# A change to a kernel

A Trainium2 kernel in raw Bass. Each change is traced through the code before it is run; then its result is given, and at the end why.

## The inputs

From the reference program:

~~~python
D_MODEL = 1024
BATCH = 1
SEQ = 256
DEPTH = 2
CHUNK = 64
Q_BLOCK = 128
A_HEADS = 8
A_HEAD_DIM = 64
A_WIDTH = A_HEADS * A_HEAD_DIM
IDX_HEADS = 8
IDX_DIM = 64
TOPK_MAX = 256
B_WIDTH = 512
B_GROUPS = 8
SHORT_CONV = 3
C_WIDTH = 512
POOL_WINDOWS = (2, 4, 8, 16)
C_GROUPS = len(POOL_WINDOWS)
C_GROUP_DIM = C_WIDTH // C_GROUPS
D_HEADS = 8
D_NOPE = 64
D_ROPE = 32
D_V = 64
Q_LORA = 384
KV_LORA = 256
ROPE_BASE = 10000.0
D_FF = 2816
FFN_CONV = 3
LN_EPS = 1e-5
RMS_EPS = 1e-6
DN_ALPHA = (2 * DEPTH) ** 0.25
DN_BETA = (8 * DEPTH) ** -0.25
NEG = -1e30
EVEN_SIZES = (A_WIDTH, A_WIDTH, A_WIDTH, IDX_HEADS * IDX_DIM, IDX_DIM, IDX_HEADS,
              B_WIDTH, B_WIDTH, B_WIDTH)
EVEN_IN = sum(EVEN_SIZES)
EVEN_OUT = A_WIDTH + B_WIDTH
ODD_SIZES = (C_WIDTH, Q_LORA, KV_LORA, D_ROPE)
ODD_IN = sum(ODD_SIZES)
ODD_OUT = C_WIDTH + D_HEADS * D_V
N_EVEN = (DEPTH + 1) // 2
N_ODD = DEPTH // 2
DEPTH_2 = 1
HEAD_DIM = 64
N_HEADS_SB = 8
N_HEADS_FOX = 8
N_HEADS_MOBA = 8
def setup_inputs(seed=0):
    out = dict(first_inputs(seed))
    for name, value in second_inputs(seed + 1).items():
        if name != "x":
            out[name + "_2"] = value
    return out
def setup_inputs(seed=0):
    import zlib
    import numpy as np
    out = dict(_drawn_inputs(seed))
    spreads = {}
    factors = {'ada_b': 3.943,
     'ln_mix_g': 3.239,
     'ln_mix_b': 2.726,
     'ln_ffn_g': 3.396,
     'ln_ffn_b': 3.044,
     'q_norm_g': 8.0,
     'w_uq': 3.067,
     'kv_norm_g': 8.0,
     'norm_mix_2': 4.403,
     'norm_mlp_2': 9.459,
     'norm_final_2': 7.376}
    for name, (base, spread) in spreads.items():
        noise = np.random.default_rng([zlib.crc32(name.encode()), seed]).standard_normal(out[name].shape)
        drawn = base * np.exp(spread * noise) if base else spread * noise
        out[name] = __import__('jax').numpy.asarray(drawn.astype(out[name].dtype))
    for name, factor in factors.items():
        out[name] = (out[name] * factor).astype(out[name].dtype)
    return out
~~~

## The kernel

This version passes the check below. Parts that the changes do not touch are left out, as marked.

~~~python
from contextlib import ExitStack
import numpy as np
import concourse.bass as bass
from concourse import mybir
ALU = mybir.AluOpType
ACT = mybir.ActivationFunctionType
AX = mybir.AxisListType
F32 = mybir.dt.float32
F32R = mybir.dt.float32r
P = 128
S = 256
TT = S // P
D = 1024
KD = D // P
DH = 64
HEADS = 8
CHUNK = 64
TOPK = S // 4
D_FF = 2816
NB_FF = D_FF // P
# ... lines 21 to 38 left out
UC = 256
CHUNKW = KD * UC
AC = 512
MOD_BLOCKS = 6 * D // AC
# ... lines 43 to 73 left out
DSA, MLA, FOX, MOBA = range(4)
ATT_SET = {DSA: 0, MLA: 0, FOX: 0, MOBA: 1}
def build(nc, W, consts, out):
# ... lines 77 to 83 left out
    G_QKV = {DSA: [unit("qkv", ev_in, UC * j, UC, KD) for j in range(6)]}
    G_CX = []
# ... lines 86 to 88 left out
    G_BG = [unit("bg", ev_in, 2120 + UC * j, UC, KD) for j in range(2)]
    G_EO = [unit("ev_out", W["ev_w_out"][0], UC * j, UC, KD) for j in range(4)]
# ... lines 91 to 98 left out
    FFN_G0 = [ffn_units(0, W["ffn_w_up"][0], NB_FF, D_FF)]
# ... lines 100 to 103 left out
    def head_unit(name, src, h0, nh, c0, nc_, nkt):
        units.append(dict(name=name, width=nkt * nh * nc_, n=nh * nc_, nh=nh, hc=nc_, h0=h0, c0=c0, nkt=nkt,
                          src=src, kind="heads"))
# ... lines 107 to 114 left out
    G_QKV[FOX] = [unit("qkv", w2in, 1536 + UC * j, UC, KD) for j in range(6)]
    G_QKV[MOBA] = [unit("qkv", w2in, 3080 + UC * j, UC, KD) for j in range(6)]
# ... lines 117 to 129 left out
    turns = {}
    used, filled = [0] * 8, [0] * 8
    def turn(name, bank):
        filled[bank] += name[0] != "pv" and not (name[0] == "acc" and name[2] == 3)
        turns[name] = (bank, used[bank], filled[bank])
# ... lines 135 to 142 stand in the diff
    turn("stage", 6)
    turn(("modc", 0, 0), 7)
# ... lines 145 to 151 left out
    for h in range(HEADS):
        turn(("idx", h), h % 3)
    turn("wi", 6)
# ... lines 155 to 161 stand in the diff
    ffn_turns(0)
    turn(("modc", 1, 0), 6)
    ht_turns(2)
    for w in range(2):
        for half in range(2):
# ... lines 167 to 181 left out
    for st in range(HEADS + 2):
# ... lines 183 to 191 left out
    with ctx:
        def sb(name, shape, dt=F32):
            return ctx.enter_context(nc.sbuf_tensor(name, shape, dt))
        def sem(name):
            return ctx.enter_context(nc.semaphore(name))
# ... lines 197 to 199 left out
        rawd = [sb(f"raw_down{i}", [P, D]) for i in range(2)]
        down = sb("down", [P, 2, 2, D], F32R)
        accg = sb("accg", [P, 6 * D])
# ... lines 203 to 209 stand in the diff
        ada1 = sb("ada1", [P, CHUNKW])
        cst = sb("consts", [P, N_CONST])
        work = sb("work", [P, 3072])
        grow = sb("gate_rows", [P, 2, D])
        cols = sb("cols", [P, 512])
        small = sb("small", [P, 256])
# ... lines 216 to 225 stand in the diff
            return att[:, a, 1024:2048].rearrange("p (b t) -> p b t", b=4)
        def vv(a):
            return att[:, a, 2048:3072].rearrange("p (t n) -> p t n", t=TT)
# ... lines 229 to 231 left out
        stage = [work[:, P * i:P * (i + 1)] for i in range(4)]
# ... lines 233 to 242 left out
        cond = cols[:, 440:448]
# ... lines 244 to 283 left out
        krT = att[:, 1, 512:768]
        sq_scr = att[:, 1, 768:768 + Q_LORA]
        latn = att[:, 1, 1152:1152 + 1280].rearrange("p (t n) -> p t n", t=TT)
# ... lines 287 to 310 stand in the diff
        cg_ready, yb_hi = sem("cg_ready"), sem("yb_hi")
        tap_done, gate_done, silu_done, prod_done, act_hi, act_lo = (sem(n) for n in (
            "tap_done", "gate_done", "silu_done", "prod_done", "act_hi", "act_lo"))
        lat_sq, lat_norm, lat_hi, lat_lo = sem("lat_sq"), sem("lat_norm"), sem("lat_hi"), sem("lat_lo")
        pool_ready, pool_hi, pool_lo, rot_ready, pool_zero = (sem(n) for n in (
            "pool_ready", "pool_hi", "pool_lo", "rot_ready", "pool_zero"))
        f_log, c_ready = sem("f_log"), sem("c_ready")
        z_ready, soft_log, w_ready = sem("z_ready"), sem("soft_log"), sem("w_ready")
        gate_ready, mix_ready, mix_hi = sem("gate_ready"), sem("mix_ready"), sem("mix_hi")
# ... lines 320 to 324 left out
        def full(eng, name):
            b, _, k = turns[name]
            eng.wait_ge(bank_full[b], k)
            return bank[b]
        def evacuated(eng, name):
            b, k, _ = turns[name]
            eng.wait_ge(bank_free[b], k + 1)
        def free(name):
            return bank_free[turns[name][0]]
        def unit_full(eng, g):
            eng.wait_ge(bank_full[4 + g % 2], g // 2 + 1)
            return bank[4 + g % 2]
        def unit_evacuated(eng, g):
            eng.wait_ge(bank_free[4 + g % 2], g // 2 + 1)
        def unit_free(g):
            return bank_free[4 + g % 2]
        class Chain:
            def __init__(self, eng, semaphore):
                self.eng, self.sem, self.base, self.k = eng, semaphore, 0, 0
            def mark(self, ins):
                self.k += 1
                ins.then_inc(self.sem, 1)
                return self.k
            def need(self, k):
                self.eng.wait_ge(self.sem, self.base + k)
# ... lines 350 to 358 left out
        for a, fill in ((FOX, G_QKV[MOBA]), (MOBA, G_QKVS)):
            halves = [(g, part) for g in fill for part in range(2)]
            FILL[a] = {st: [halves[st + 1]] for st in range(HEADS + 2)}
            FILL[a][0] = halves[:2]
# ... lines 363 to 373 stand in the diff
        STAGED = [(stage[0][0:12, :], rows(W["ev_conv_w"][0])), (stage[0][12:16, :], rows(W["pool_scale"])),
                  (stage[0][16:19, :], rows(W["q_norm_g"])), (stage[0][19:21, :], rows(W["kv_norm_g"])),
                  (stage[0][21:29, :], rows(W["norm_mix_2"])), (stage[0][29:37, :], rows(W["norm_mlp_2"])),
# ... lines 377 to 379 left out
                  (bfor, W["b_forget_2"].rearrange("a n -> n a"))]
        for layer in range(2):
            for part in range(2):
# ... lines 383 to 389 stand in the diff
            def load_unit(g):
                u, s = units[g], g % 2
                if g >= 2:
                    sp_.wait_ge(lo_up, g - 1)
                if u["kind"] == "pair":
                    dst = raw[s][:, :].rearrange("p (t a n) -> p t a n", t=KD, a=2)
                    for a in range(2):
                        src = u["src"][:, u["c0"][a]:u["c0"][a] + P].rearrange("(t p) n -> p t n", p=P)
                        sp_.dma_start(dst[:, :, a, :], src).then_inc(raw_in[s], 16)
                elif u["kind"] == "heads":
                    nkt, n = u["nkt"], u["n"]
                    for lo, hi in ((0, 1), (1, nkt)):
                        for t in range(lo, hi):
                            dst = raw[s][:, t * n:(t + 1) * n].rearrange("p (h c) -> p h c", h=u["nh"])
                            src = u["src"][t * P:(t + 1) * P, u["h0"]:u["h0"] + u["nh"], u["c0"]:u["c0"] + u["hc"]]
                            sp_.dma_start(dst, src).then_inc(raw_in[s], 16)
                else:
                    nkt, n = u["nkt"], u["n"]
                    dst = raw[s][:, 0:nkt * n].rearrange("p (t n) -> p t n", t=nkt)
                    src = u["src"][:, u["c0"]:u["c0"] + n].rearrange("(t p) n -> p t n", p=P)
# ... lines 410 to 448 stand in the diff
                sp_.wait_ge(lo_up, b + (g0 - 1))
                if u["kind"] == "pair":
                    dst = raw[s][:, :].rearrange("p (t a n) -> p t a n", t=KD, a=2)
                    for a in range(2):
                        src = u["src"][:, bass.ds(b * P + a * D_FF, P)].rearrange("(t p) n -> p t n", p=P)
                        sp_.dma_start(dst[:, :, a, :], src).then_inc(raw_in[s], 16)
                else:
                    dst = raw[s][:, 0:KD * P].rearrange("p (t n) -> p t n", t=KD)
                    for a in range(2):
                        src = u["src"][a * 512:(a + 1) * 512, bass.ds(b * P, P)].rearrange("(t p) n -> p t n", p=P)
                        sp_.dma_start(dst[:, 4 * a:4 * a + 4, :], src).then_inc(raw_in[s], 16)
            def load_down(f, b, k):
                d0 = FFN_D0[f]
                if not (isinstance(b, int) and d0 + b < 2):
                    sp_.wait_ge(lo_dn, b + (d0 - 1))
# ... lines 464 to 470 stand in the diff
                load_down(f, 0, 0)
                with sp_.Fori(1, FFN_NB[f] // 2) as i:
                    for k in range(2):
                        load_up(f, 2 * i + k, i, k)
                        load_down(f, 2 * i + (k - 1), 1 - k)
                load_down(f, FFN_NB[f] - 1, 1)
# ... lines 477 to 483 stand in the diff
                load_unit(g)
            evacuated(sp_, ("modr", 1, 1, 1))
            sp_.dma_start(pool_w, W["pool_w"][0].rearrange("g c d -> c g d")).then_inc(pw_in, 16)
# ... lines 487 to 492 left out
            for tt in range(TT):
                sp_.wait_ge(row_ready, 13 + tt)
                sp_.dma_start(out[0, P * tt:P * (tt + 1), :], xn[:, tt, :]).then_inc(out_done, 16)
            sp_.wait_ge(out_done, 16 * TT)
# ... lines 497 to 502 left out
        def _(pool):
            def lo_unit(g):
# ... lines 505 to 508 left out
                nc.gpsimd.tensor_tensor(ul[g % 2][:, 0:w], raw[g % 2][:, 0:w], uh[g % 2][:, 0:w].bitcast(F32),
                                        ALU.subtract).then_inc(lo_up, 1)
            def lo_down(d):
                pool.wait_ge(hi_dn, d + 1)
                s = d % 2
                nc.gpsimd.tensor_tensor(down[:, s, 1, :], rawd[s][:, :], down[:, s, 0, :].bitcast(F32),
                                        ALU.subtract).then_inc(lo_dn, 1)
            def power(n, src, w, eps):
                pool.wait_ge(var_ready, n + 1)
                nc.gpsimd.tensor_scalar(rstd[:, 0:w], src, eps, None, ALU.add).then_inc(pool_chain, 1)
# ... lines 519 to 529 stand in the diff
                lo_down(d0)
                def body(i, k):
# ... lines 532 to 534 left out
                    nc.gpsimd.tensor_tensor(ul[s][:, 0:w], raw[s][:, 0:w], uh[s][:, 0:w].bitcast(F32),
                                            ALU.subtract).then_inc(lo_up, 1)
                    pool.wait_ge(hi_dn, b + (d0 + 2))
                    nc.gpsimd.tensor_tensor(down[:, 1 - k, 1, :], rawd[1 - k][:, :], down[:, 1 - k, 0, :].bitcast(F32),
                                            ALU.subtract).then_inc(lo_dn, 1)
# ... lines 540 to 578 left out
        def _(act):
            link = Chain(act, act_chain)
            def hi_unit(g):
# ... lines 582 to 587 left out
                nc.scalar.activation(uh[s][:, 0:w], raw[s][:, 0:w], ACT.Copy).then_inc(hi_up, 1)
            def hi_down(d):
# ... lines 590 to 592 left out
                    act.wait_ge(down_done, d - 1)
                nc.scalar.activation(down[:, s, 0, :], rawd[s][:, :], ACT.Copy).then_inc(hi_dn, 1)
# ... lines 595 to 603 stand in the diff
                                     ).then_inc(unit_free(g), 1)
                hi_unit(g + 2)
# ... lines 606 to 618 left out
            def evac_pt(a, h):
# ... lines 620 to 622 left out
                nc.scalar.activation(PT[h % 2], b[:, 0:384], ACT.Copy).then_inc(free(("tr", a, h)), 1)
            def out_high(a, p):
                act.wait_ge(pv_done, att_count(a, 2 * p + 1))
                b = bank[turns["pv", a, p][0]]
                nc.scalar.activation(ATT_OUT[a][0][:, p, :], b[:, 0:256], ACT.Copy).then_inc(o_hi, 1)
# ... lines 628 to 643 left out
            def ffn(f):
                g0, d0, nb = FFN_G0[f], FFN_D0[f], FFN_NB[f]
                w = units[g0]["width"]
                half = units[g0]["kind"] == "pair"
                act0 = sum(FFN_NB[:f])
                hi_down(d0)
                def body(i, k, fixed):
                    b, s = 2 * i + k, (g0 + k) % 2
                    prod = bank[6][:, S * k:S * (k + 1)]
                    def act_high():
                        nc.scalar.activation(acth[k], prod, ACT.Copy).then_inc(act_hi, 1)
                    act.wait_ge(bank_full[4 + s], i + ((g0 + k) // 2 + 1))
                    if half:
                        cw = conv_w[f]
                        nc.scalar.activation(fv[k], bank[4 + s][:, 0:256], ACT.Copy,
                                             scale=cw[:, bass.ds(b + 2 * 44, 1)])
                        nc.scalar.activation(fg[k], bank[4 + s][:, 256:512], ACT.Copy,
                                             scale=cw[:, bass.ds(b + (2 * 44 + 22), 1)]).then_inc(tap_done, 1)
                    else:
                        nc.scalar.activation(fv[k], bank[4 + s][:, 0:256], ACT.Relu).then_inc(tap_done, 1)
# ... lines 664 to 667 left out
                    else:
                        act.wait_ge(raw_in[s], i * 32 + (raw_need[g0 + k] + 32))
                        nc.scalar.activation(uh[s][:, 0:w], raw[s][:, 0:w], ACT.Copy).then_inc(hi_up, 1)
                    if half:
                        act.wait_ge(gate_done, b + (act0 + 1))
                        if not (fixed and act0 + b == 0):
# ... lines 674 to 680 stand in the diff
                        act.wait_ge(prod_done, b + (act0 + 1))
                        act_high()
# ... lines 683 to 685 left out
                    else:
                        act.wait_ge(rawd_in[1 - k], i * 16 + (16 * ((d0 + k + 1) // 2) + 16))
                        act.wait_ge(down_done, b + d0)
                        nc.scalar.activation(down[:, 1 - k, 0, :], rawd[1 - k][:, :], ACT.Copy).then_inc(hi_dn, 1)
# ... lines 690 to 696 left out
            act.dma_start(stage_c, W["c"].rearrange("a (b n) -> (a b) n", n=P)).then_inc(c_in, 16)
            i0, i1 = CONST_AT["ident"]
            act.dma_start(cst[:, i0:i1], consts[:, i0:i1]).then_inc(c_in, 16)
            for dst, src in STAGED:
                act.dma_start(dst, src).then_inc(stage_in, 16)
# ... lines 702 to 705 left out
            nc.scalar.activation(cond, b[:, 0:KD], ACT.Exp, scale=-1.0).then_inc(cond_exp, 1)
# ... lines 707 to 725 left out
            def cg(i, g):
# ... lines 727 to 729 left out
                nc.scalar.activation(cgb[i % 2], b[:, 0:256], ACT.Copy).then_inc(cg_ready, 1)
# ... lines 731 to 733 left out
            def gated(g):
                act.wait_ge(bg_ready, g - G_BG[0] + 1)
# ... lines 736 to 744 left out
            act.wait_ge(row_ready, 2)
# ... lines 746 to 752 left out
            for g in G_Z:
                n = units[g]["n"]
                b = unit_full(act, g)
                nc.scalar.activation(zrow[:, :, at:at + n], b[:, 0:2 * n].rearrange("p (t n) -> p t n", t=TT),
                                     ACT.Copy).then_inc(unit_free(g), 1)
                hi_unit(g + 2)
# ... lines 759 to 765 stand in the diff
                act.wait_ge(lat_sq, 2 * tt + 1)
                nc.scalar.activation(sq_scr[:, 0:KV_LORA], zrow[:, tt, Q_LORA:Q_LORA + KV_LORA], ACT.Square,
# ... lines 768 to 771 left out
            for i, (k0, k1) in enumerate(((0, 2), (2, 4), (4, 5))):
                evacuated(act, f"latT{i}")
                n = k1 - k0
                nc.scalar.activation(lat_h[:, k0:k1, :], lat_f[:, 512 * (i % 2):512 * (i % 2) + 256 * n]
                                     .rearrange("p (k t) -> p k t", k=n), ACT.Copy).then_inc(lat_hi, 1)
# ... lines 777 to 786 left out
            nc.scalar.activation(krT, b[:, 0:256], ACT.Copy).then_inc(free("krT"), 1)
# ... lines 788 to 852 left out
        def _(pe):
            def begin(name):
                b, k, _ = turns[name]
                if k:
                    pe.wait_ge(bank_free[b], k)
                return bank[b]
            def done(ins, name):
                ins.then_inc(bank_full[turns[name][0]], 1)
# ... lines 861 to 869 left out
            def unit_cols(g, mh, ml, blocks=(0, P), ready=None, part=None):
# ... lines 871 to 873 left out
                for i, c in enumerate(blocks):
                    if part not in (None, i):
                        continue
                    for kt in range(nkt):
                        if ready and i == 0:
                            pe.wait_ge(*ready(kt))
# ... lines 880 to 884 left out
            def unit_rows(g, sth, stl, ready=None, order=None, part=None):
# ... lines 886 to 888 left out
                for tt in range(TT):
                    if part not in (None, tt):
                        continue
                    for i, kt in enumerate(order):
                        if ready and tt == 0:
                            pe.wait_ge(*ready(kt))
                        a, t = slice(kt * n, kt * n + n), slice(P * tt, P * (tt + 1))
                        mm = product(o[:, n * tt:n * (tt + 1)], sth[:, kt, t], stl[:, kt, t], uh[s][:, a], ul[s][:, a],
                                     i == 0, i == len(order) - 1)
# ... lines 898 to 904 stand in the diff
                    if ready is not None:
                        pe.wait_ge(row_ready, ready + tt)
                    for kt in range(KD):
# ... lines 908 to 911 left out
            def mod_columns(layer, parts):
                name = ("modc", layer, parts[0])
                o = begin(name)
                for i, part in enumerate(parts):
# ... lines 916 to 930 stand in the diff
            def score(a, h):
                o = begin(("score", a, h))
                p0, blk = DH * (h % 2), h // 2
                q, k = qT(ATT_SET[a])[p0:p0 + DH, blk, :], kT(ATT_SET[a])[p0:p0 + DH, blk, :]
                for tt, (c0, n) in enumerate(((0, P), (P, S))):
                    t = slice(P * tt, P * (tt + 1))
                    one = a in (DSA, MOBA)
                    mm = nc.tensor.matmul(o[:, c0:c0 + n], q[:, t], k[:, 0:n], start=True, stop=one)
                    if a == MLA:
                        r0 = D_ROPE * (h % 4)
                        mm = nc.tensor.matmul(o[:, c0:c0 + n], qrT[r0:r0 + D_ROPE, h // 4, t],
                                              krT[r0:r0 + D_ROPE, 0:n], start=False, stop=True,
                                              tile_position=(r0, 0))
                    if a == FOX:
                        mm = nc.tensor.matmul(o[:, c0:c0 + n], ident[0:8, h:h + 1].to_broadcast([8, P]),
                                              f_t[1][:, 0:n], start=False, stop=True)
                done(mm, ("score", a, h))
# ... lines 948 to 952 left out
            def weighted(a, h, t, set_):
# ... lines 954 to 956 left out
                nc.tensor.matmul(o[p0:p0 + DH, 0:S], v[:, 0, DH * h:DH * (h + 1)], t[:, 0:S], start=True, stop=False)
                nc.tensor.matmul(o[p0:p0 + DH, P:S], v[:, 1, DH * h:DH * (h + 1)], t[:, S:S + P],
# ... lines 959 to 967 stand in the diff
                        if st == 2:
                            for g in v_units:
# ... lines 970 to 977 left out
            def ffn(f):
# ... lines 979 to 981 left out
                def up(i, k, ready=None, fixed=False):
# ... lines 983 to 985 left out
                    for j, c in enumerate(range(0, n, P)):
                        for kt in range(KD):
                            if ready and j == 0:
                                pe.wait_ge(*ready(kt))
# ... lines 990 to 1016 left out
            pe.wait_ge(c_in, 32)
# ... lines 1018 to 1032 stand in the diff
            pe.wait_ge(wi_rows, 1)
            o = begin("wi")
# ... lines 1035 to 1186 left out
        def _(dve):
            link = Chain(dve, dve_chain)
            V = nc.vector
            def modulation_add(s, kt, q, acc, out_):
                w, dst = ada[s][:, AC * q:AC * (q + 1)], out_ if kt == KD - 1 else acc
                if kt == 0:
# ... lines 1193 to 1199 stand in the diff
                for q in range(KD // 2):
                    ins = modulation_add(s, KD // 2 * s + q, q, acc, accg[:, AC * block:AC * (block + 1)])
                    if q < KD // 2 - 1:
                        link(ins)
                ins.then_inc(ada_acc, 1)
            def mod_columns(layer, parts):
                name = ("modc", layer, parts[0])
                o = full(dve, name)
                for i, part in enumerate(parts):
                    sh, sc = (modT[:, layer, 16 * part + 8 * k:16 * part + 8 * k + 8] for k in range(2))
                    link(V.scalar_tensor_tensor(sc, o[:, 16 * i + 8:16 * i + 16], 1.0, sc, ALU.add, ALU.add))
                    ins = V.tensor_tensor(sh, o[:, 16 * i:16 * i + 8], sh, ALU.add)
                    if part != parts[-1]:
                        link(ins)
                ins.then_inc(free(name), 1)
                evacuated(dve, name)
            def mod_rows(layer, w):
                dve.wait_ge(grow_in, 32 if layer == 0 else 16 * (3 + w))
                for half in range(2):
                    name = ("modr", layer, w, half)
                    o, c = full(dve, name), slice(512 * half, 512 * (half + 1))
                    V.scalar_tensor_tensor(grow[:, w, c], o[:, :], 1.0, grow[:, w, c], ALU.add, ALU.add
                                           ).then_inc(free(name), 1)
# ... lines 1223 to 1242 stand in the diff
                link(V.bn_aggr(mv[:, tt, :], bnst[:, tt, 0:6 * chunks]))
            def layer_norm(n, rows):
# ... lines 1245 to 1254 left out
                for tt in range(TT):
                    V.scalar_tensor_tensor(x[:, tt, :], x[:, tt, :], rstd[:, tt:tt + 1], lnrow[:, 1, :],
                                           ALU.mult, ALU.add).then_inc(row_ready, 1)
                dve.wait_ge(row_ready, 2 * (rows + 1))
# ... lines 1259 to 1263 left out
            def rms_rows(n, scale):
                dve.wait_ge(rstd_ready, n + 1)
                for tt in range(TT):
                    V.tensor_scalar(xn[:, tt, :], x[:, tt, :], rstd[:, tt:tt + 1], scale, ALU.mult, ALU.mult
                                    ).then_inc(row_ready, 1)
# ... lines 1269 to 1334 left out
            def ffn(f):
                g0, d0, nb = FFN_G0[f], FFN_D0[f], FFN_NB[f]
                half = units[g0]["kind"] == "pair"
                act0 = sum(FFN_NB[:f])
                def body(i, k):
# ... lines 1340 to 1346 left out
                    def modulation(q):
# ... lines 1348 to 1350 left out
                        ins.then_inc(ada_acc, 1)
                    dve.wait_ge(tap_done, b + (act0 + 1))
                    if half:
                        gate = link.mark(tap(1, 1))
                        value = link.mark(tap(0, 1))
                        link.need(gate)
                        tap(1, 2).then_inc(gate_done, 1)
# ... lines 1358 to 1365 stand in the diff
                        V.tensor_tensor(prod, fv[k], prod, ALU.mult).then_inc(prod_done, 1)
                        if f == 0:
                            link.need(step)
                            step = modulation(1)
                    else:
                        V.tensor_tensor(prod, bank[4 + s][:, 0:S], fv[k], ALU.mult).then_inc(bank_free[4 + s], 1)
                    dve.wait_ge(act_hi, b + (act0 + 1))
                    V.tensor_tensor(actl[k], prod, acth[k].bitcast(F32), ALU.subtract).then_inc(act_lo, 1)
# ... lines 1374 to 1393 left out
                mark = gated(0) if f < 2 else None
                for j, (tt, i) in enumerate(chunks):
                    c, o = slice(512 * i, 512 * (i + 1)), bank[j]
                    if f < 2:
# ... lines 1398 to 1401 left out
                        mark = after
                    else:
# ... lines 1404 to 1407 left out
                        V.tensor_tensor(x[:, tt, c], x[:, tt, c], o[:, :], ALU.add).then_inc(free(("acc", f, j)), 1)
# ... lines 1409 to 1417 left out
            dve.wait_ge(cond_exp, 1)
            link(V.tensor_scalar(cond, cond, 1.0, None, ALU.add))
# ... lines 1420 to 1437 stand in the diff
                r = bank[turns["idx", h][0]]
                if h:
                    evacuated(dve, ("idx", h - 1))
                for tt, (c0, n) in enumerate(((0, P), (P, S))):
                    w, d, t = wi[:, 8 * tt + h:8 * tt + h + 1], idx[:, c0:c0 + n], r[:, c0:c0 + n]
                    if h == 0:
                        ins = V.tensor_scalar(d, t, w, None, ALU.mult)
# ... lines 1445 to 1452 stand in the diff
                d = idx[:, c0:c0 + n]
                link(V.tensor_tensor(d, d, C("chunk")[:, P:S] if tt == 0 else C("chunk"), ALU.add))
                for _ in range(TOPK // 8):
                    link(V.max(top8, d))
                    link(V.match_replace(d, top8, d, REMOVED))
# ... lines 1458 to 1464 stand in the diff
                p_ = o[:, S:2 * S]
                link(V.tensor_tensor(p_, p_, cgb[b % 2], ALU.mult))
                link(V.tensor_scalar(ybc[:, b, :], p_, ev_conv[:, 8 + b:9 + b], None, ALU.mult))
                for back in (1, 2):
                    w = ev_conv[:, 4 * (2 - back) + b:4 * (2 - back) + b + 1]
                    ins = V.scalar_tensor_tensor(ybc[:, b, back:S], p_[:, 0:S - back], w, ybc[:, b, back:S],
                                                 ALU.mult, ALU.add)
# ... lines 1472 to 1477 stand in the diff
                    i = g - G_BG[0]
                    o = unit_full(dve, g)[:, :].rearrange("p (k t) -> p k t", k=2)
                    V.tensor_tensor(o, o, ybc[:, 2 * i:2 * i + 2, :], ALU.mult).then_inc(bg_ready, 1)
# ... lines 1481 to 1494 stand in the diff
            h_columns(1, modT[:, 0, 24:32], modT[:, 0, 16:24])
            mod_rows(0, 1)
            ffn(0)
# ... lines 1498 to 1504 stand in the diff
            link(V.tensor_scalar(var[:, 0:2], sqs[:, 0:2], 1.0 / Q_LORA, RMS_EPS, ALU.mult, ALU.add))
            V.tensor_scalar(var[:, 2:4], sqs[:, 2:4], 1.0 / KV_LORA, RMS_EPS, ALU.mult, ALU.add).then_inc(var_ready, 1)
# ... lines 1507 to 1554 left out
            for gi, win in enumerate(WINDOWS):
                src, w, n = upad[:, gi, :], 1, 0
                while w < win:
                    dst = pp[n % 2]
                    link(V.tensor_tensor(dst[:, PAD:PAD + S], src[:, PAD:PAD + S], src[:, PAD - w:PAD + S - w], ALU.add))
                    src, w, n = dst, 2 * w, n + 1
# ... lines 1561 to 1675 left out
~~~

## The check

Each version is built for the chip and then run in the instruction-level simulator with its race detector on. The run must end, and the outputs must be finite and agree with the reference within bounds. A version can fail by a data race, a semaphore race, a deadlock, NaN or inf, wrong values, a read of memory that it has not written, or a refusal by the build. The simulator fills memory that was never written with NaN and refuses most reads of bytes that still belong to an earlier tile.

## Change 1, to the kernel above

~~~diff
--- before.py
+++ after.py
@@ -135,8 +135,8 @@
         used[bank] += 1
     def att_turns(a):
         for h in range(HEADS):
-            turn(("score", a, h), h % 3)
-            turn(("tr", a, h), h % 3)
+            turn(("score", a, h), h % 4)
+            turn(("tr", a, h), h % 4)
             if h % 2 == 0:
                 turn(("pv", a, h // 2), 6 + h // 2 % 2)
     turn("cond", 6)
@@ -155,7 +155,7 @@
     att_turns(DSA)
     for half in range(2):
         turn(("modr", 0, 0, half), half)
-    turn(("modc", 0, 1), 7)
+    turn(("modc", 0, 1), 2)
     for half in range(2):
         turn(("modr", 0, 1, half), 6 + half)
     ht_turns(1)
@@ -203,7 +203,7 @@
         x = sb("x", [P, TT, D])
         hh = sb("h_hi", [P, KD, S], F32R)
         hl = sb("h_lo", [P, KD, S], F32R)
-        hf = sb("h_full", [P, 4 * S])
+        hf = sb("h_full", [P, KD, S])
         yh = sb("y_hi", [P, KD, S], F32R)
         yl = sb("y_lo", [P, KD, S], F32R)
         att = sb("att", [P, 2, 3072])
@@ -216,10 +216,11 @@
         def C(name):
             return cst[:, CONST_AT[name][0]:CONST_AT[name][1]]
         ident, ones = C("ident"), C("ones")
-        ada = [att[:, 1, 0:CHUNKW], ada1[:, :]]
+        ada = [att[:, 1, 0:CHUNKW], ada1[:, :], att[:, 0, 0:CHUNKW], accg[:, 4 * D:4 * D + CHUNKW]]
         kiT = att[:, 1, 2304:2560]
-        qiT = hf[:, :].rearrange("p (b t) -> p b t", b=4)
-        ybc = hf[:, :].rearrange("p (b t) -> p b t", b=4)
+        hff = hf[:, :, :].rearrange("p k t -> p (k t)")
+        qiT = hf[:, 0:4, :]
+        ybc = hf[:, 0:4, :]
         def qT(a):
             return att[:, a, 0:1024].rearrange("p (b t) -> p b t", b=4)
         def kT(a):
@@ -287,24 +288,26 @@
         downf = down[:, :, :, :].rearrange("p a b n -> p (a b n)")
         lat_h = downf[:, 0:1280].rearrange("p (k t) -> p k t", k=5)
         lat_l = downf[:, 1280:2560].rearrange("p (k t) -> p k t", k=5)
-        lat_f = hf[:, :]
+        lat_f = hff[:, 0:4 * S]
         gates = accg[:, :].rearrange("p (k t) -> p k t", k=24)
         o_h = [yh[:, 0:4, :], yh[:, 4:8, :], downf[:, 0:1024].rearrange("p (k t) -> p k t", k=4)]
         o_l = [yl[:, 0:4, :], yl[:, 4:8, :], downf[:, 1024:2048].rearrange("p (k t) -> p k t", k=4)]
-        f_t = [hf[0:8, 256 * i:256 * (i + 1)] for i in range(4)]
+        f_t = [hf[0:8, i, :] for i in range(4)]
         bank = [ctx.enter_context(nc.psum_tensor(f"bank{i}", [P, 512], F32)) for i in range(8)]
         bank_full = [sem(f"bank_full{i}") for i in range(8)]
         bank_free = [sem(f"bank_free{i}") for i in range(8)]
         raw_in = [sem(f"raw_in{i}") for i in range(2)]
         rawd_in = [sem(f"rawd_in{i}") for i in range(2)]
         ada_in = [sem(f"ada_in{i}") for i in range(2)]
+        mod_in = [sem(f"mod_in{i}") for i in range(4)]
         hi_up, lo_up, hi_dn, lo_dn = sem("hi_up"), sem("lo_up"), sem("hi_dn"), sem("lo_dn")
         down_done = sem("down_done")
         c_in, stage_in, const_in, x_in, ln_in, pw_in, grow_in, out_done = (sem(n) for n in (
             "c_in", "stage_in", "const_in", "x_in", "ln_in", "pool_w_in", "gate_rows_in", "out_done"))
         dve_chain, act_chain, pool_chain = sem("dve_chain"), sem("act_chain"), sem("pool_chain")
-        cond_exp, ada_acc = sem("cond_exp"), sem("ada_acc")
-        row_ready, h_hi, h_lo = sem("row_ready"), sem("h_hi"), sem("h_lo")
+        cond_exp, ada_acc, mod_done = sem("cond_exp"), sem("ada_acc"), sem("mod_done")
+        row_ready, h_hi = sem("row_ready"), sem("h_hi")
+        h_lo = [sem("h_lo_even"), sem("h_lo_odd")]
         var_ready, rstd_ready = sem("var_ready"), sem("rstd_ready")
         idx_relu, wi_rows, bg_ready = sem("idx_relu"), sem("wi_rows"), sem("bg_ready")
         max_ready, exp_done, pv_done, o_hi = (sem(n) for n in ("max_ready", "exp_done", "pv_done", "o_hi"))
@@ -363,11 +366,18 @@
             FILL[a][HEADS + 1] = halves[-2:]
         FILL["stick"] = {i: [(G_GATE[i], 0), (G_GATE[i], 1)] for i in range(10)}
         DONE = {a: {st: [g for g, part in fill if part == 1] for st, fill in f.items()} for a, f in FILL.items()}
-        ADA_FIRST = range(0, 8)
-        ADA_IDX = {1 + i: [8 + i] for i in range(6)}
-        ADA_TOP = [14, 15]
-        ADA_ATT = {2: [16], 9: [17]}
-        ADA_OUT = {0: [18, 19], 1: [20, 21], 2: [22], 3: [23]}
+        MOD_UNITS = 2 * D // UC
+        MOD_0 = 2 * (MOD_BLOCKS - MOD_UNITS * UC // AC)
+        SUM_FIRST = [0, 1]
+        SUM_IDX = {0: [2], 2: [3], 4: [4], 6: [5]}
+        SUM_TOP = [[6], [7]]
+        SUM_CONV = [[8], [9], [10], [11]]
+        SUM_OUT = [[12], [13], [14], [15]]
+        def half_at(a):
+            a += 2 * MOD_BLOCKS - MOD_0
+            return a // (2 * MOD_BLOCKS), a // 2 % MOD_BLOCKS, a % 2
+        def summed(eng, layer, j):
+            eng.wait_ge(ada_acc, 2 * MOD_BLOCKS * layer + 2 * j + 2 - (2 * MOD_BLOCKS - MOD_0))
         block = ctx.enter_context(nc.Block())
         def rows(a):
             return a.rearrange("a (b n) -> (a b) n", n=P)
@@ -383,7 +393,7 @@
                 r0, at = 24 * part, 37 + 32 * layer + 16 * part
                 STAGED.append((stage[0][at:at + 16, :], rows(W["ada_b"][layer:layer + 1, P * r0:P * (r0 + 16)])))
         def ada_half(a):
-            layer, j, half = a // (2 * MOD_BLOCKS), a // 2 % MOD_BLOCKS, a % 2
+            layer, j, half = half_at(a)
             return W["ada_w"][layer][AC * half:AC * (half + 1), AC * j:AC * (j + 1)].rearrange("(t p) n -> p t n", p=P)
         @block.sync
         def _(sp_):
@@ -410,39 +420,46 @@
                     m = nkt // 2
                     for a, b in ((0, m), (m, nkt)):
                         sp_.dma_start(dst[:, a:b, :], src[:, a:b, :]).then_inc(raw_in[s], 16)
+            def load_mod(e):
+                if e >= 4:
+                    sp_.wait_ge(mod_done, e - 3)
+                sp_.dma_start(ada[e % 4].rearrange("p (t n) -> p t n", t=KD),
+                              W["ada_w"][0][:, UC * e:UC * (e + 1)].rearrange("(t p) n -> p t n", p=P)
+                              ).then_inc(mod_in[e % 4], 16)
             def load_ada(a):
                 s = a % 2
                 if a >= 2:
                     sp_.wait_ge(ada_acc, a - 1)
+                else:
+                    sp_.wait_ge(mod_done, 5 + a)
                 sp_.dma_start(ada[s].rearrange("p (t n) -> p t n", t=KD // 2), ada_half(a)).then_inc(ada_in[s], 16)
-            for a in range(2):
+            for e in range(5):
+                load_mod(e)
+            sp_.dma_start(x[:, :, :], W["x"][0].rearrange("(t p) n -> p t n", p=P)).then_inc(x_in, 16)
+            for e in range(5, 7):
+                load_mod(e)
+            load_unit(0)
+            load_mod(7)
+            load_unit(1)
+            for a in SUM_FIRST:
                 load_ada(a)
-            sp_.dma_start(x[:, :, :], W["x"][0].rearrange("(t p) n -> p t n", p=P)).then_inc(x_in, 16)
-            for a in range(2, 6):
-                load_ada(a)
-            load_unit(0)
-            for a in range(6, 8):
-                load_ada(a)
-            for g in range(1, G_QKV[DSA][2]):
+            for g in range(2, G_QKV[DSA][2]):
                 load_unit(g)
             for h in range(HEADS):
-                for a in ADA_IDX.get(h, []):
-                    load_ada(a)
                 if h % 2 == 0:
                     load_unit(G_QKV[DSA][2 + h // 2])
-            for a in ADA_TOP:
-                load_ada(a)
-            for g in G_CX + G_BG:
+                for a in SUM_IDX.get(h, []):
+                    load_ada(a)
+            for i, g in enumerate(G_CX + G_BG):
                 load_unit(g)
-            for st in range(HEADS + 2):
-                for a in ADA_ATT.get(st, []):
+                for a in (SUM_TOP + SUM_CONV)[i]:
                     load_ada(a)
-                for g in DONE[DSA].get(st, []):
-                    load_unit(g + 2)
-            for j, g in enumerate(G_EO):
-                for a in ADA_OUT[j]:
+            for g, halves in zip(G_EO, SUM_OUT):
+                load_unit(g)
+                for a in halves:
                     load_ada(a)
-                load_unit(g + 2)
+            for k in range(2):
+                load_unit(FFN_G0[0] + k)
             def load_up(f, b, i, k):
                 g0 = FFN_G0[f]
                 s, u = (g0 + k) % 2, units[g0]
@@ -464,7 +481,7 @@
                 sp_.dma_start(rawd[k][:, :], FFN_DOWN[f][bass.ds(b * P, P), :]).then_inc(rawd_in[k], 16)
             def load_all_ffn(f):
                 if f == 0:
-                    load_ada(2 * MOD_BLOCKS)
+                    load_ada(MOD_0)
                 else:
                     for k in range(2):
                         load_up(f, k, 0, k)
@@ -477,7 +494,7 @@
             load_all_ffn(0)
             for g in G_Z[:2]:
                 load_unit(g)
-            load_ada(4 * MOD_BLOCKS - 1)
+            load_ada(MOD_0 + 2 * MOD_BLOCKS - 1)
             for g in G_Z[2:] + G_U:
                 load_unit(g)
             for g in G_QN:
@@ -519,11 +536,11 @@
                 pool.wait_ge(pool_chain, n + 2)
                 nc.gpsimd.tensor_tensor(rstd[:, 0:w], rstd[:, 0:w], half_neg[:, 0:w], ALU.pow).then_inc(rstd_ready, 1)
             def h_low(n):
-                for q in range(4):
+                for q in (0, 2):
                     pool.wait_ge(h_hi, 4 * n + q + 1)
-                    nc.gpsimd.tensor_tensor(hl[:, 2 * q:2 * q + 2, :],
-                                            hf[:, 512 * (q % 2):512 * (q % 2) + 512].rearrange("p (k t) -> p k t", k=2),
-                                            hh[:, 2 * q:2 * q + 2, :].bitcast(F32), ALU.subtract).then_inc(h_lo, 1)
+                    k = slice(2 * q, 2 * q + 2)
+                    nc.gpsimd.tensor_tensor(hl[:, k, :], hf[:, k, :], hh[:, k, :].bitcast(F32), ALU.subtract
+                                            ).then_inc(h_lo[0], 1)
             def ffn(f):
                 g0, d0, nb = FFN_G0[f], FFN_D0[f], FFN_NB[f]
                 w = units[g0]["width"]
@@ -595,9 +612,8 @@
             def h_high(n):
                 for q in range(4):
                     evacuated(act, ("ht", n, q))
-                    nc.scalar.activation(hh[:, 2 * q:2 * q + 2, :],
-                                         hf[:, 512 * (q % 2):512 * (q % 2) + 512].rearrange("p (k t) -> p k t", k=2),
-                                         ACT.Copy).then_inc(h_hi, 1)
+                    k = slice(2 * q, 2 * q + 2)
+                    nc.scalar.activation(hh[:, k, :], hf[:, k, :], ACT.Copy).then_inc(h_hi, 1)
             def evac(g, dst, scale=1.0):
                 b = unit_full(act, g)
                 nc.scalar.activation(dst, b[:, :].rearrange("p (k t) -> p k t", k=2), ACT.Copy, scale=scale
@@ -674,7 +690,7 @@
                             act.wait_ge(act_lo, b + act0)
                         nc.scalar.activation(prod, fg[k], ACT.Silu).then_inc(silu_done, 1)
                         if f == 0:
-                            act.wait_ge(ada_acc, b + 2 * MOD_BLOCKS)
+                            act.wait_ge(ada_acc, b + MOD_0)
                             act.dma_start(ada[1 - k].rearrange("p (t n) -> p t n", t=KD // 2),
                                           W["ada_w"][1][AC * (1 - k):AC * (2 - k), bass.ds(i * AC + AC * k, AC)]
                                           .rearrange("(t p) n -> p t n", p=P)).then_inc(ada_in[1 - k], 16)
@@ -759,7 +775,7 @@
                 at += n
             for g in G_Z[1:]:
                 unit_evacuated(act, g)
-            act.wait_ge(ada_acc, 4 * MOD_BLOCKS - 1)
+            act.wait_ge(ada_acc, MOD_0 + 2 * MOD_BLOCKS - 1)
             for tt in range(TT):
                 nc.scalar.activation(sq_scr, zrow[:, tt, 0:Q_LORA], ACT.Square, accum_out=sqs[:, tt:tt + 1]
                                      ).then_inc(lat_sq, 1)
@@ -898,7 +914,7 @@
                 if part != 0:
                     mm.then_inc(bank_full[4 + s], 1)
             def h_ready(n):
-                return lambda kt: (h_lo, 4 * n + kt // 2 + 1)
+                return lambda kt: (h_lo[kt // 2 % 2], 2 * n + kt // 4 + 1)
             def transpose_rows(n, src, ready=None):
                 o = [begin(("ht", n, q)) for q in range(4)]
                 for tt in range(TT):
@@ -916,15 +932,28 @@
                     for j in range(16):
                         block = 6 * part + j // 4
                         if j % 4 == 0:
-                            pe.wait_ge(ada_acc, 2 * (MOD_BLOCKS * layer + block) + 2)
+                            summed(pe, layer, block)
                         c = AC * block + P * (j % 4)
                         mm = nc.tensor.matmul(o[:, 16 * i + j:16 * i + j + 1], accg[:, c:c + P], ones[:, 0:1],
                                               start=True, stop=True)
                 done(mm, name)
+            def mod_unit(e):
+                o = begin(("modc", 0, 0)) if e == 0 else bank[turns["modc", 0, 0][0]]
+                pe.wait_ge(mod_in[e % 4], 16 * (e // 4 + 1))
+                for i in range(UC // P):
+                    j = UC // P * e + i
+                    for kt in range(KD):
+                        a = slice(UC * kt + P * i, UC * kt + P * (i + 1))
+                        mm = nc.tensor.matmul(o[:, j:j + 1], ada[e % 4][:, a], cond[:, kt:kt + 1],
+                                              start=kt == 0, stop=kt == KD - 1)
+                if e == MOD_UNITS - 1:
+                    done(mm, ("modc", 0, 0))
+                else:
+                    mm.then_inc(mod_done, 1)
             def mod_rows(layer, w):
                 for half in range(2):
                     block = 6 * w + 4 + half
-                    pe.wait_ge(ada_acc, 2 * (MOD_BLOCKS * layer + block) + 2)
+                    summed(pe, layer, block)
                     o = begin(("modr", layer, w, half))
                     mm = nc.tensor.matmul(o[:, :], ones, accg[:, AC * block:AC * (block + 1)], start=True, stop=True)
                     done(mm, ("modr", layer, w, half))
@@ -959,9 +988,10 @@
                                  start=False, stop=True).then_inc(pv_done, 1)
             def attention(a, filler, v_units):
                 score(a, 0)
+                score(a, 1)
                 for st in range(HEADS + 2):
-                    if st + 1 < HEADS:
-                        score(a, st + 1)
+                    if st + 2 < HEADS:
+                        score(a, st + 2)
                     if 1 <= st <= HEADS:
                         transpose_p(a, st - 1)
                     if st >= 2:
@@ -1018,15 +1048,20 @@
             o = begin("cond")
             mm = nc.tensor.transpose(o[:, 0:KD], stage_c, ident[0:KD, 0:KD])
             done(mm, "cond")
+            evacuated(pe, "cond")
+            for e in range(5):
+                mod_unit(e)
             pe.wait_ge(stage_in, 16 * len(STAGED))
             o = begin("stage")
             for i, n in enumerate((PCOLS, P, P, 8)):
                 mm = nc.tensor.transpose(o[:, P * i:P * i + n], stage[i][0:n, :], ident[0:n, 0:n])
             done(mm, "stage")
+            mod_unit(5)
             pe.wait_ge(const_in, 16)
             pe.wait_ge(x_in, 16)
             transpose_rows(0, x)
-            mod_columns(0, (0,))
+            for e in range(6, MOD_UNITS):
+                mod_unit(e)
             for g in G_QI:
                 unit_cols(g, hh, hl, ready=h_ready(0))
             unit_cols(G_KI, hh, hl, blocks=(64, 0))
@@ -1193,7 +1228,7 @@
                     return V.tensor_scalar(dst, w, cond[:, 0:1], None, ALU.mult)
                 return V.scalar_tensor_tensor(dst, w, cond[:, kt:kt + 1], acc, ALU.mult, ALU.add)
             def modulation_half(a, acc):
-                s, block = a % 2, a // 2 % MOD_BLOCKS
+                s, block = a % 2, half_at(a)[1]
                 dve.wait_ge(ada_in[s], 16 * (a // 2 + 1))
                 if a:
                     dve.wait_ge(ada_acc, a)
@@ -1223,20 +1258,28 @@
                 for half in range(2):
                     evacuated(dve, ("modr", layer, w, half))
             def h_columns(n, scale, shift):
-                for q in range(4):
+                def whole(q):
                     o = full(dve, ("ht", n, q))
-                    if q >= 2:
-                        dve.wait_ge(h_lo, 4 * n + q - 1)
                     for i in range(2):
-                        kt, dst = 2 * q + i, hf[:, 512 * (q % 2) + S * i:512 * (q % 2) + S * (i + 1)]
+                        kt = 2 * q + i
+                        dst, src = hf[:, kt, :], o[:, S * i:S * (i + 1)]
                         if shift is None:
-                            ins = V.tensor_scalar(dst, o[:, S * i:S * (i + 1)], scale[:, kt:kt + 1], None, ALU.mult)
+                            ins = V.tensor_scalar(dst, src, scale[:, kt:kt + 1], None, ALU.mult)
                         else:
-                            ins = V.tensor_scalar(dst, o[:, S * i:S * (i + 1)], scale[:, kt:kt + 1], shift[:, kt:kt + 1],
-                                                  ALU.mult, ALU.add)
+                            ins = V.tensor_scalar(dst, src, scale[:, kt:kt + 1], shift[:, kt:kt + 1], ALU.mult, ALU.add)
                         if i == 0:
-                            link(ins)
+                            link.mark(ins)
                     ins.then_inc(free(("ht", n, q)), 1)
+                def low(q):
+                    dve.wait_ge(h_hi, 4 * n + q + 1)
+                    k = slice(2 * q, 2 * q + 2)
+                    V.tensor_tensor(hl[:, k, :], hf[:, k, :], hh[:, k, :].bitcast(F32), ALU.subtract
+                                    ).then_inc(h_lo[1], 1)
+                for q in range(3):
+                    whole(q)
+                low(1)
+                whole(3)
+                low(3)
             def chunk_statistics(tt, i, n):
                 return V.bn_stats(bnst[:, tt, 6 * i:6 * i + 6], x[:, tt, n * i:n * (i + 1)])
             def aggregate(tt, chunks):
@@ -1358,8 +1401,8 @@
                         link.need(value)
                         tap(0, 2).then_inc(bank_free[4 + s], 1)
                         if f == 0:
-                            dve.wait_ge(ada_in[k], i * 16 + 16 * (MOD_BLOCKS + 1))
-                            dve.wait_ge(ada_acc, b + 2 * MOD_BLOCKS)
+                            dve.wait_ge(ada_in[k], i * 16 + 16 * (MOD_0 // 2 + 1))
+                            dve.wait_ge(ada_acc, b + MOD_0)
                             step = modulation(0)
                         dve.wait_ge(silu_done, b + (act0 + 1))
                         dve.wait_ge(bank_free[4 + s], i + ((g0 + k) // 2 + 1))
@@ -1420,18 +1463,17 @@
             link(V.reciprocal(cond, cond))
             V.tensor_tensor(cond, bank[turns["cond"][0]][:, 0:KD], cond, ALU.mult).then_inc(free("cond"), 1)
             evacuated(dve, "cond")
-            for a in ADA_FIRST[:4]:
-                modulation_half(a, bank[5][:, :])
             o = full(dve, "stage")
             link(V.tensor_copy(cols[:, 0:PCOLS], o[:, 0:PCOLS]))
             link(V.tensor_copy(conv_w[0][:, 0:P], o[:, P:2 * P]))
             link(V.tensor_copy(conv_w[1][:, 0:P], o[:, 2 * P:3 * P]))
             link(V.tensor_copy(conv_w[0][:, P:132], o[:, 3 * P:3 * P + 4]))
             V.tensor_copy(conv_w[1][:, P:132], o[:, 3 * P + 4:3 * P + 8]).then_inc(free("stage"), 1)
-            for a in ADA_FIRST[4:]:
-                modulation_half(a, bank[5][:, :])
+            evacuated(dve, "stage")
             mod_columns(0, (0,))
             h_columns(0, modT[:, 0, 8:16], modT[:, 0, 0:8])
+            for a in SUM_FIRST:
+                modulation_half(a, bank[7][:, :])
             evacuated(dve, "wi")
             for h in range(HEADS):
                 dve.wait_ge(idx_relu, h + 1)
@@ -1445,8 +1487,8 @@
                     else:
                         ins = V.scalar_tensor_tensor(d, t, w, d, ALU.mult, ALU.add)
                 ins.then_inc(free(("idx", h)), 1)
-                for a in ADA_IDX.get(h, []):
-                    modulation_half(a, bank[3][:, :])
+                for a in SUM_IDX.get(h, []):
+                    modulation_half(a, bank[7][:, :])
             evacuated(dve, ("idx", HEADS - 1))
             dve.wait_ge(const_in, 16)
             for tt, (c0, n) in enumerate(((0, P), (P, S))):
@@ -1458,7 +1500,8 @@
                 m = distm[:, c0:c0 + n]
                 link(V.tensor_scalar(m, d, REMOVED / 1.5, BIG, ALU.is_gt, ALU.mult))
                 link(V.tensor_tensor(m, m, C("dist_chunk")[:, P:S] if tt == 0 else C("dist_chunk"), ALU.add))
-                modulation_half(ADA_TOP[tt], bank[3][:, :])
+                for a in SUM_TOP[tt]:
+                    modulation_half(a, bank[7][:, :])
             for b, g in enumerate(G_CX):
                 o = unit_full(dve, g)
                 dve.wait_ge(cg_ready, b + 1)
@@ -1472,6 +1515,8 @@
                     if back == 1:
                         link(ins)
                 ins.then_inc(unit_free(g), 1)
+                for a in SUM_CONV[b]:
+                    modulation_half(a, bank[7][:, :])
             unit_evacuated(dve, G_CX[-1])
             def dsa_between(st):
                 for g in DONE[DSA].get(st, []):
@@ -1481,14 +1526,12 @@
                     dve.wait_ge(yb_hi, i + 1)
                     V.tensor_tensor(yl[:, 4 + 2 * i:6 + 2 * i, :], o, yh[:, 4 + 2 * i:6 + 2 * i, :].bitcast(F32),
                                     ALU.subtract).then_inc(unit_free(g), 1)
-                for a in ADA_ATT.get(st, []):
-                    modulation_half(a, bank[3][:, :])
             attention(DSA, dsa_between)
             mod_rows(0, 0)
             dve.wait_ge(x_in, 16)
             def later_modulation(j):
-                for a in ADA_OUT[j]:
-                    modulation_half(a, bank[3][:, :])
+                for a in SUM_OUT[j]:
+                    modulation_half(a, bank[7][:, :])
             mixer_residual(G_EO, 0, later_modulation)
             layer_norm(0, 0)
             mod_columns(0, (1,))
@@ -1498,7 +1541,7 @@
             layer_norm(1, 1)
             mod_columns(1, (0, 1))
             h_columns(2, modT[:, 1, 8:16], modT[:, 1, 0:8])
-            for a in (46, 47):
+            for a in range(MOD_0 + NB_FF, MOD_0 + 2 * MOD_BLOCKS):
                 modulation_half(a, bank[7][:, :])
             mod_rows(1, 0)
             dve.wait_ge(lat_sq, 4)
~~~

### Trace

1. The hunks in order.
- `att_turns`: score and tr move from banks `h % 3` to `h % 4`.
- `modc 0 1` moves from bank 7 to bank 2.
- `hf` grows from `[P, 4*S]` to `[P, KD, S]`; `hff`, `qiT`, `ybc`, `lat_f` and `f_t` are re-expressed.
- `ada` gets four slots, adding `att[:, 0, 0:2048]` and `accg[:, 4096:6144]`.
- Semaphores: `mod_in[4]`, `mod_done`, and `h_lo` split in two.
- Schedule: the `SUM_*` lists, `half_at`, `summed`, `MOD_0`.
- SP: `load_mod`, a `load_ada` guard, a new load order.
- Pool: `h_low` keeps q = 0, 2. ACT: `h_high` indexing and ADA constants.
- PE: `h_ready`, `mod_unit`, two scores ahead.
- DVE: `h_columns` with `low(1)` and `low(3)`, accumulator in bank 7, new positions for the halves.

2. Constants. `MOD_UNITS` = 2048/256 = 8 and `MOD_0` = 2*(12-4) = 16. `half_at(0)` gives 8 → layer 0, block 4, half 0. `half_at(15)` = 23 → block 11, half 1. `half_at(16)` = 24 → layer 1, block 0. `half_at(39)` = 47 → block 11, half 1. `summed(0, 4)` waits 2; `summed(0, 11)` waits 16; `summed(1, 11)` waits 40. All match one `ada_acc` increment per half.

3. `mod_unit` values. Unit e holds columns 256e to 256e+255 as `(t n)`. Output column j = 2e+i takes `ada[...][:, 256kt+128i : +128]` against `cond[:, kt]`, so o[p, j] is the product for output 128j+p. The old form took `c = AC*block + P*(j%4)` = 128j for part 0. Same layout. Each column's eight-step group closes before the next `start`, and the Trainium skill's PSUM page says `first_mm` clears bits and not data, so finished columns survive. The last unit covers j = 14, 15. Both operands are F32 in SBUF and the target is one bank.

4. `cond` before use: `evacuated(pe, "cond")` waits `bank_free[6] >= 1`, posted by the DVE multiply that writes `cond`. Closed.

5. Can a slot be overwritten early? `load_mod(4)` waits `mod_done` 1 (unit 0, slot 0); `load_mod(7)` waits 4 (unit 3, slot 3). `load_ada(0)` waits 5 (unit 4, slot 0) and `load_ada(1)` waits 6 (unit 5, slot 1). `mod_in[s]` sees 16 then 32, the second DMA issued only after the first was consumed, so no shared-semaphore fill. Slot 2 is q/k of set 0: its ACT writers follow unit matmuls which PE issues after `mod_unit(7)`. Slot 3 is accg blocks 8 to 11, first written by half 9; DVE has passed `full(modc 0 0)`, counted by unit 7's last matmul. Closed.

6. Start-up cycle? SP: mods 0–4 (4 needs unit 0), x, 5 (needs 2), 6 (needs 3), unit 0, mod 7 (needs 4), unit 1, ada 0 (needs 5), ada 1 (needs 6). PE: units 0–4, stage, unit 5, x transposes, units 6 and 7. No load waits on something behind it. `stage` begins in bank 6 after cond is free. DVE reads stage, then waits modc. No cycle.

7. Bank 7 as DVE accumulator. `modc 0 0` is read and waited free before `SUM_FIRST`. The next printed PE use is `("pv", DSA, 1)`, which needs probabilities that come after DVE has entered `attention(DSA)`, behind SUM_IDX, SUM_TOP and SUM_CONV. A pair is split, e.g. half 2 at h=0 and half 3 at h=2; between them only idx banks 0–2 and wi in bank 6 are touched. SUM_OUT runs after attention. Then `modr 0 1 1` takes bank 7 and waits `summed(0, 11)` = 16, the last SUM_OUT half. `modc 0 1` needs block 9, `ada_acc` 12, reached after SUM_CONV, so it could run beside SUM_OUT; that is why bank 2 is needed.

8. Is bank 2 ordered for `modc 0 1`? The table puts it after the DSA turns and before `ht_turns(1)`. PE's call order lies in omitted lines. If the transposes of n = 1 came first and shared bank 2, counts would be wrong. DVE consumes modc before `h_columns(1)`. Nothing printed shows a reversal.

9. SP order after the index stage. h=0: QKV[2], then ada 2 (needs `ada_acc` 1, from SUM_FIRST); DVE uses it after idx 0, whose bank is already freed, so PE can go on to idx 3. h=2: QKV[3], ada 3. h=6: QKV[5], ada 5. Then six CX/BG units pair with halves 6..11: half 8 sits behind load CX[2], which needs `lo_up` of CX[0]; half 11 behind BG[1], which needs CX[3] split, after CX[1] is consumed. DVE has freed CX[3] by then. Half 15 sits behind EO[3], needing EO[1] split after BG[1], finished during attention. The load set matches the old `g + 2` loads. No cycle seen.

10. FFN counts. Evens 0..16 give `ada_in[0]` = 9*16 = 144; DVE at i=0, k=0 waits 16*(8+1) = 144. ACT at b=0 waits `ada_acc` 16 and loads half 17; at b=21 it waits 37 and loads half 38 into slot 0. SP `load_ada(39)` waits 38. The tail runs 38, 39; half 38 waits 16*20 = 320, and evens 0..38 number 20. ACT's wait 39 before `sq_scr` covers slot 0's last reader. Closed.

11. `h_columns`. The two halves of `whole(q)` write disjoint blocks, so `link.mark` without a wait loses no dependency; later chain values still count it. The second instruction posts `bank_free`; the skill describes VectorE's queue as strict FIFO, and the later one signals last. `low(q)` waits `h_hi` 4n+q+1, posted by ACT after that `bank_free`, so its same-engine read of `hf` is covered by a semaphore rather than by the drain. ACT needs only `ht` frees 0..q, all posted before each `low`. No cycle.

12. `h_lo` split: kt=2 waits odd ≥ 2n+1 (`low(1)`), kt=4 even ≥ 2n+2 (Pool q=2), kt=7 odd ≥ 2n+2. One engine per semaphore, so no mixed increments. `hf` reuse as `qiT` follows unit matmuls that waited on both. Overwriting `hl` follows the PE transposes through `full(ht)`. Closed.

13. Attention lookahead: score 4 at st=2 takes bank 0 after tr 0, issued at st=1. The old score 3 at st=2 also waited tr 0. At st=5 score 7 needs tr 3, issued at st=4. Table order score h, tr h, score h+4, tr h+4 is the issue order. Do omitted lines use bank 3 as scratch in MLA, FOX or MOBA? Those are not printed; the printed bank 3 scratch uses all move to bank 7.

14. Space: `hf` grows 4 KiB. Printed tensors without raw/uh/ul come to about 151 KiB, and three omitted lines plus `N_CONST` prevent a full total.

15. Forecast. The riskiest accesses are the DVE accumulator in bank 7, closed by `full(modc 0 0)` before and `summed(pe, 0, 11)` after, and slot 3 in accg, closed by the same modc wait. What remains open is unprinted: PE order around bank 2, other bank 3 users, and the space. No fault is met in the printed lines, so a pass is expected.

Verdict before the run: it passes the check (chance of passing: 79 in 100).

### Result

The version passed the check.

## Why change 1 passed

A near version failed with a data race:

~~~text
PsumBankConflict: PSUM bank conflict (core 0): PE WRITE(bank7) and the earlier DVE READ(bank7) both use PSUM bank 7, partitions 0-31, and nothing orders them: the earlier instruction is DVE instruction #232 and engine PE is only synchronized with DVE instructions through #218.
[cut]
~~~

From that version to this one:

~~~diff
--- before.py
+++ after.py
@@ -156,5 +156,5 @@
     for half in range(2):
         turn(("modr", 0, 0, half), half)
-    turn(("modc", 0, 1), 7)
+    turn(("modc", 0, 1), 2)
     for half in range(2):
         turn(("modr", 0, 1, half), 6 + half)
~~~

The place most easily broken is DVE's modulation accumulator, which the change moves from bank 3 (bank 5 for the start-up halves) to bank 7 (`modulation_half(a, bank[7][:, :])`) beside bank 7's PE turns. `mod_columns(0, (1,))` reads blocks 6 to 9. Its `summed` waits are therefore `ada_acc` 6, 8, 10 and 12, which cover halves 0 to 11. `SUM_OUT` still has halves 12 to 15 to accumulate in bank 7. With `turn(("modc", 0, 1), 7)`, `begin` waits only for frees of earlier turns, and DVE's scratch use takes no turn. PE may write while DVE reads.

The near run reports this kind of pair: PE WRITE(bank7) against the earlier DVE READ(bank7), #232, with PE synchronized only through #218. That #232 belongs to a `SUM_OUT` half is likely. The two versions differ only in `turn(("modc", 0, 1), 2)`, which takes the PE write out of bank 7. The next printed bank 7 turn, `("modr", 0, 1, 1)`, waits `summed` for block 11, `ada_acc` 16, after the last such half. Before the change modc also sat in bank 7, but the accumulator was in bank 3.

The rule comes from the message, and the Trainium skill's PSUM page agrees: two engines on one bank and quadrant must be ordered.

On a chip. No chip run of this version is shown, and a pass in the simulator leaves that open.

The trace in hindsight. Step 7 decided it. It found that modc needs only `ada_acc` 12, "so it could run beside SUM_OUT; that is why bank 2 is needed", and closed modr's bank 7 turn with 16; the near run bears out the first, and the pass agrees with the second.

One detail of step 7 is false: "between them only idx banks 0–2 and wi in bank 6 are touched". DVE executes `evacuated(dve, "wi")` before the h loop, so wi is finished before half 2 at h=0.

Steps 8, 13 and 14 rested on left-out lines: PE's call order around bank 2, other users of bank 3, and the space total. The pass settles all three for the simulator and the build. The other counts recompute as stated, the 151 KiB partial sum included.

To carry over. When a change moves an engine's untracked scratch accumulator into a PSUM bank that has scheduled turns, compare the count each later turn's writer waits for with the last scratch access; here 12 is too small and 16 is enough.
